# A change to a kernel

A Trainium2 kernel in raw Bass. Each change is traced through the code before it is run; then its result is given, and at the end why.

## The inputs

From the reference program:

~~~python
D_MODEL = 1024
BATCH = 1
SEQ = 256
DEPTH = 2
ATT_HEADS = 8
ATT_QK_DIM = 64
ATT_V_DIM = 2 * ATT_QK_DIM
ATT_QK_WIDTH = ATT_HEADS * 2 * ATT_QK_DIM
ATT_WIDTH = ATT_HEADS * ATT_V_DIM
ROPE_THETA = 10000.0
Q_BLOCK = 128
CONV_WIDTH = 1024
CONV_KERNEL = 31
DN_HEADS = 8
DN_HEAD_DIM = 128
DN_WIDTH = DN_HEADS * DN_HEAD_DIM
DN_SHORT_CONV = 4
DN_CHUNK = 64
N_BRANCHES = 3
RMS_EPS = 1e-6
LN_EPS = 1e-5
IN_WIDTHS = (ATT_QK_WIDTH, ATT_QK_WIDTH, ATT_WIDTH, ATT_WIDTH,
             2 * CONV_WIDTH, CONV_WIDTH,
             DN_WIDTH, DN_WIDTH, DN_WIDTH, DN_WIDTH, DN_HEADS, DN_HEADS,
             N_BRANCHES * D_MODEL)
IN_DIM = sum(IN_WIDTHS)
_first_inputs = first_inputs
_narrow_inputs = first_inputs
CTX_LEN = 256
GRID_W = 64
N_HEADS = 8
N_KV_HEADS = 2
KV_GROUP = N_HEADS // N_KV_HEADS
HEAD_DIM = 128
ATTN_WIDTH = N_HEADS * HEAD_DIM
KV_WIDTH = N_KV_HEADS * HEAD_DIM
ROPE_AXIS_DIM = HEAD_DIM // 2
HYENA_WIDTH = D_MODEL // 2
HYENA_PROJ = 3 * HYENA_WIDTH
def setup_inputs(seed=0):
    out = dict(first_inputs(seed))
    for name, value in second_inputs(seed + 1).items():
        if name != "x":
            out[name + "_2"] = value
    return out
def setup_inputs(seed=0):
    import zlib
    import numpy as np
    out = dict(_drawn_inputs(seed))
    spreads = {}
    factors = {'ctx_2': 5.777,
     'b_mod_2': 5.959,
     'norm_mix_2': 3.162,
     'q_norm_2': 8.0,
     'k_norm_2': 8.0,
     'conv_b_2': 8.0,
     'filt_b1_2': 3.381,
     'filt_b2_2': 4.342,
     'filt_freq_2': 6.013,
     'norm_ffn_2': 2.822}
    for name, (base, spread) in spreads.items():
        noise = np.random.default_rng([zlib.crc32(name.encode()), seed]).standard_normal(out[name].shape)
        drawn = base * np.exp(spread * noise) if base else spread * noise
        out[name] = jnp.asarray(drawn.astype(out[name].dtype))
    for name, factor in factors.items():
        out[name] = (out[name] * factor).astype(out[name].dtype)
    return out
~~~

## The kernel

This version passes the check below. Parts that the changes do not touch are left out, as marked.

~~~python
import math
import numpy as np
import concourse.bass as bass
from concourse import mybir
from contextlib import ExitStack
P = 128
D = 1024
KD = D // P
T = 256
NT = T // P
DEPTH = 2
HEADS = 8
# ... lines 13 to 23 left out
TWO_PI = 2.0 * math.pi
# ... lines 25 to 29 left out
MOD_COLS = 32
MOD_TILES = P // MOD_COLS
# ... lines 32 to 127 left out
EARLY_CZ = 4
# ... lines 129 to 140 left out
MOD_PARTS = [(0, 3), (3, 5), (5, 6)]
# ... lines 142 to 157 left out
    both = []
    for row, turn, out in zip(spread(rows, len(outs)), spread([None] + turns[:-1], len(outs)), outs):
        both += turn + row + [out]
    both = [x for x in both if x] + turns[-1:]
# ... lines 162 to 177 left out
def branch_gates(l):
    gates = [("d_out", l, i) for i in range(0, 2 * KD, 2)]
# ... lines 180 to 188 left out
def chunk_order():
# ... lines 190 to 209 left out
    for l in range(DEPTH):
# ... lines 211 to 224 left out
        for half in range(FF_PARTS[l]):
            add("gu", max(2, 2 * KF * half // FF_PARTS[l]), 2 * KF * (half + 1) // FF_PARTS[l])
            add("down", KD * half, KD * (half + 1))
# ... lines 228 to 230 left out
ORDER = chunk_order()
MOD_TURNS = [("modt", l, i) for l in range(DEPTH) for i in range(MODS)]
CHUNK = {x: j for j, x in enumerate(ORDER)}
DRAINED, count = {}, 0
# ... lines 235 to 242 stand in the diff
        return 2 * KD if i % 2 == 0 else 0
    if name == "v2":
        return 2 * KD if i == 0 else 0
    if name == "oh" and i % 2:
        return KH
    return {"down": KF // FF_PARTS[l], "mod": 4 * KD, "modt": 0}.get(name, KD)
def is_split(name, l, i):
    if name == "oa" and l == 0:
        return i % 2 == 0
    return name not in ("mod", "modt")
# ... lines 253 to 258 stand in the diff
    t = s = 0
    for j, (name, l, i) in enumerate(ORDER):
        n = n_tiles(name, l, i)
        last = j + {"v": 1, "v2": 3}.get(name, 0)
        stream += [last] * n
# ... lines 264 to 276 left out
        before = (t // TILES - RING + 1) * TILES
# ... lines 278 to 284 left out
PIECES = piece_table()
def held_steps():
    held = {}
    for l in range(DEPTH):
        parts = KD * FF_PARTS[l]
        groups = [[("d_out", l, i) for i in range(1, 2 * KD, 2)], [("w_out", l, m) for m in range(KD)],
                  [("oh", l, i) for i in range(2 * KD)], [("w_out2", l, m) for m in range(KD)],
# ... lines 292 to 298 stand in the diff
HELD = held_steps()
PIECE_OF = {piece[0]: piece for piece in PIECES}
N_TILES = sum(n_tiles(name, l, i) for name, l, i in ORDER)
N_LOADS = -(-N_TILES // (TILES * RING)) * RING
def build(nc, w_stream, params, fw4, pos, xT, ctxT, consts, out):
# ... lines 304 to 309 left out
    MUL, ADD, SUB, MAX = ALU.mult, ALU.add, ALU.subtract, ALU.max
    ctx = ExitStack()
    with ctx:
# ... lines 313 to 317 left out
        def sem(name):
            if name not in made:
                made[name] = ctx.enter_context(nc.semaphore(name))
            return made[name]
# ... lines 322 to 331 left out
        X = sb("X", KD, 2 * T)
        XL = typed("XL", START["X"], KD, 2 * T)
        H = sb("H", KD, 2 * T)
        HL = typed("HL", START["H"], KD, 2 * T)
        HH = sb("HH", KD, 2 * T, dt=F32R)
# ... lines 337 to 361 left out
        ps = ctx.enter_context(nc.psum_tensor("ps", [P, 4, 512], F32))
        ps_flat = ps[:, :, :].rearrange("p a b -> p (a b)")
# ... lines 364 to 367 left out
        def PR(name, at=0, n=1):
            a = PARAM_AT[name] + at
            return prm[:, a:a + n]
# ... lines 371 to 381 left out
        DN = cut(big, 8432, 24, T)
        CV = X[:, :, T:2 * T]
        MG = H[:, :, T:2 * T]
        AT_S = cut(at_buf, 0, 2, 2 * T)
        AT_A = cut(at_buf, 1024, 2, 2 * T)
        AT_T = cut(at_buf, 2048, 2, 2 * T)
        CVH, CVL = HH[:, :, T:2 * T], XL[:, :, T:2 * T]
# ... lines 389 to 402 left out
        BETA, G, GC, NGC, BEG, B0, B1, B2 = (ba[:, j, :].rearrange("p (c h) -> p c h", c=NT) for j in range(8))
        EXA = ba[:, 8, 0:HEADS]
# ... lines 405 to 410 stand in the diff
        N_TOK = [2 * T, T]
        Q2_ = cut(big, 0, HEADS, 2 * T)
# ... lines 413 to 416 left out
        VX = cut(big, 10240, KH, 2 * T)
# ... lines 418 to 425 left out
        MG2L = [cut(big_r, at, KH, 2 * T)[:, m, :] for at in (4096, 8192) for m in range(KH)]
        MG2H = cut(big_r, 0, KD, 2 * T)
# ... lines 428 to 433 stand in the diff
        YFT = sq.rearrange("p (a b) -> p a b", a=4)
        ANGI = cut(at_buf, 0, T).bitcast(I32)
# ... lines 436 to 443 left out
        HN_BASE1 = lambda l: 6 * l
# ... lines 445 to 449 left out
        DQ_N, DK_N, ATT_N, DO_N = (0, 1), (2, 3), 4, 5
# ... lines 451 to 454 left out
        DK_FIRST = 22
# ... lines 456 to 462 stand in the diff
        def in_place(i):
            return by_log(i) and i % 6 != ATT_N
        def x_done(i, m=KD - 1):
            name, l = {1: ("w_out", 0), 2: ("w_out", 1), 4: ("w_out2", 0), 5: ("down", 0), 6: ("w_out2", 1), 7: ("down", 1)}[i]
            return TAKE[name, l, m + (KD * (FF_PARTS[l] - 1) if name == "down" else 0)] + 1
# ... lines 468 to 488 left out
        def _(pool):
            links = [0]
            def link(ins):
                links[0] += 1
                ins.then_inc(sem("pool_link"), 1)
                pool.wait_ge(sem("pool_link"), links[0])
# ... lines 495 to 497 left out
            def ahead(j):
                while split[0] < len(PIECES) and PIECES[split[0]][4] <= HELD.get(j, j):
                    t, n, place, reader, step, who, count = PIECES[split[0]][:7]
                    split[0] += 1
                    if who:
                        continue
                    cols = slice(t % TILES * P, (t % TILES + n) * P)
                    slot = t // TILES % RING
                    pool.wait_ge(sem("high_ready"), split[0])
                    pool.tensor_tensor(ring_lo[:, slot, cols], ring[:, slot, cols],
                                       ring_hi[:, place * P:(place + n) * P].bitcast(F32), SUB).then_inc(sem(LOW_READY[0]), 1)
            def drained(name, l, i):
                ahead(CHUNK[name, l, i])
                pool.wait_ge(sem("drained"), DRAINED[name, l, i])
            def zero_conv_pad():
                pool.memset(U[:, :, 0:CONV_K - 1], 0.0).then_inc(sem("conv_pad"), 1)
            def conv_gate(l):
                for m in range(KD):
                    a, g = taken("ag", l, 2 * m), taken("ag", l, 2 * m + 1)
                    drained("ag", l, 2 * m + 1)
                    pool.tensor_tensor(U[:, m, CONV_K - 1:], take[:, a, 0:T], take[:, g, 0:T], MUL)\
                        .then_inc(sem("take_used"), 2)
            def times_z(name, l, m, branch, high, low):
                drained(name, l, m)
# ... lines 522 to 524 left out
                pool.tensor_tensor(low[:, m, :], branch[:, m, :], high[:, m, :].bitcast(F32), SUB).then_inc(sem("take_used"), 1)
            def merge(name, l, m, first):
                g, y = taken(name, l, 2 * m), taken(name, l, 2 * m + 1)
                drained(name, l, 2 * m + 1)
                if first:
                    pool.tensor_tensor(MG[:, m, :], take[:, g, 0:T], take[:, y, 0:T], MUL).then_inc(sem("take_used"), 2)
                else:
                    link(pool.tensor_tensor(take[:, y, 0:T], take[:, g, 0:T], take[:, y, 0:T], MUL))
                    pool.tensor_tensor(MG[:, m, :], MG[:, m, :], take[:, y, 0:T], ADD).then_inc(sem("take_used"), 2)
            def add_to_x(name, l, n, first=0):
                for m in range(KD):
                    drained(name, l, first + m)
                    pool.tensor_tensor(X[:, m, 0:n], X[:, m, 0:n], take[:, taken(name, l, first + m), 0:n], ADD)\
                        .then_inc(sem("take_used"), 1)
            for l in range(DEPTH):
# ... lines 540 to 543 left out
                if l == 0:
                    pool.wait_ge(sem("lam_dots"), 1)
# ... lines 546 to 552 stand in the diff
                ahead(CHUNK["az", l, 2])
                pool.wait_ge(sem("hn_done"), HN_BASE1(l) + ATT_N + 1)
                for m in range(KD):
                    times_z("az", l, m, QK, AOH, AOL)
                for m in range(KD):
                    merge("a_out", l, m, False)
                for m in range(KD):
                    y = taken("d_out", l, 2 * m + 1)
                    drained("d_out", l, 2 * m + 1)
                    link(pool.tensor_tensor(take[:, y, 0:T], DGATE[:, m, :], take[:, y, 0:T], MUL))
                    pool.tensor_tensor(MG[:, m, :], MG[:, m, :], take[:, y, 0:T], ADD).then_inc(sem("take_used"), 1)
# ... lines 564 to 567 left out
            for l in range(DEPTH):
                n = N_TOK[l]
                for h in range(HEADS if l == DEPTH - 1 else 0):
# ... lines 571 to 574 left out
                    pool.tensor_tensor(A2L[:, h, :], Q2_[:, h, 0:T], A2H[:, h, :].bitcast(F32), SUB).then_inc(sem("a2_low"), 1)
                for m in range(KD):
                    g, y = taken("oa", l, 2 * m), taken("oa", l, 2 * m + 1)
                    drained("oa", l, 2 * m + 1)
                    pool.tensor_tensor(MG2[m][:, 0:n], take[:, g, 0:n], take[:, y, 0:n], MUL).then_inc(sem("take_used"), 2)
                for m in range(KD):
                    g, y = taken("oh", l, 2 * m), taken("oh", l, 2 * m + 1)
                    drained("oh", l, 2 * m + 1)
                    link(pool.tensor_tensor(take[:, y, 0:n], take[:, g, 0:n], take[:, y, 0:n], MUL))
                    pool.tensor_tensor(MG2[m][:, 0:n], MG2[m][:, 0:n], take[:, y, 0:n], ADD).then_inc(sem("take_used"), 2)
                add_to_x("w_out2", l, n)
                per = KF // FF_PARTS[l]
                for part in range(FF_PARTS[l]):
                    for i in range(per):
                        j = 2 * (part * per + i) + 1
                        drained("gu", l, j)
                        pool.tensor_tensor(AF[l][:, i, :], AF[l][:, i, :], take[:, taken("gu", l, j), 0:n], MUL)\
# ... lines 592 to 594 left out
        def _(act):
            split = [0]
            def ahead(j):
                while split[0] < len(PIECES) and PIECES[split[0]][4] <= HELD.get(j, j):
                    t, n, place, reader, step, who, count = PIECES[split[0]][:7]
                    split[0] += 1
                    cols = slice(t % TILES * P, (t % TILES + n) * P)
                    slot = t // TILES % RING
                    act.wait_ge(sem(f"weights{slot}"), 16 * (t // TILES // RING + 1))
                    if reader is not None:
                        act.wait_ge(sem("chunk_ready"), reader + 1)
                    act.activation(ring_hi[:, place * P:(place + n) * P], ring[:, slot, cols], ACT.Copy)\
                        .then_inc(sem("high_ready"), 1)
            def ready(j):
                ahead(j)
                act.wait_ge(sem("chunk_ready"), j + 1)
                return pg[:, j % 4, :]
            def drain(j, dst, func=ACT.Copy, n=T):
                act.activation(dst, ready(j)[:, 0:n], func).then_inc(sem("drained"), 1)
            def to_take(name, l, i, func=ACT.Copy, n=T):
# ... lines 615 to 618 left out
                drain(CHUNK[name, l, i], take[:, q % 4, 0:n], func, n)
            def drain_fill(items):
                for name, l, i in items:
                    if name == "mod":
                        k = MODS * l + i
                        if k >= 2:
                            act.wait_ge(sem("drained"), DRAINED[MOD_TURNS[k - 2]])
                        act.activation(mod_rows[:, i % 2, :], ready(CHUNK[name, l, i]), ACT.Copy).then_inc(sem("drained"), 1)
                    elif name == "modt":
                        drain(CHUNK[name, l, i], mod[:, l, 4 * i:4 * i + 4, :].rearrange("p a b -> p (a b)"), n=8)
                    elif name == "dz":
# ... lines 630 to 641 stand in the diff
                if 12 * l + j >= 2:
                    act.wait_ge(sem("hconv"), 12 * l + j - 1)
                s0 = (j % 2) * 2
                act.activation(hraw[:, s0:s0 + ns, 1:T + 1],
                               ready(CHUNK["hy2", l, j])[:, 0:n].rearrange("p (s t) -> p s t", s=ns), ACT.Copy)\
                    .then_inc(sem("drained"), 1)
# ... lines 648 to 650 left out
            def inverse_root(dst, sums, eps, scale, done):
                roots[0] += 1
                act.activation(dst, sums, ACT.Ln, bias=eps, scale=scale).then_inc(sem("log_root"), 1)
                act.wait_ge(sem("log_root"), roots[0])
                act.activation(dst, dst, ACT.Exp, scale=-0.5).then_inc(sem(done), 1)
# ... lines 656 to 680 left out
            def modulate(i, l, which):
                n = N_NORM[i]
                act.wait_ge(sem("mod_done"), len(MOD_PARTS) * l + which + 1)
# ... lines 684 to 697 left out
                    .then_inc(sem("hn_sq"), 1)
# ... lines 699 to 703 left out
                    act.wait_ge(sem("hn_done"), i)
# ... lines 705 to 710 left out
                    act.activation(hn[:, 0:cols], ps_flat[:, 0:cols], ACT.Sqrt, bias=eps6, scale=scale).then_inc(sem("hn_rms"), 1)
            def filter_sin(l, k):
                act.wait_ge(sem("f_arg"), 3 * l + k + 1)
                act.activation(HQ[0:64, :], RR[0:64, 0, :], ACT.Sin).then_inc(sem("f_sin"), 1)
            def filter_spectrum(l):
                act.wait_ge(sem("kf_ready"), l + 1)
                act.activation(KFT, ps[:, :, :], ACT.Copy).then_inc(sem("kf_done"), 1)
# ... lines 718 to 756 left out
            def delta(l, u):
                i = 4 * l + u
                gaps = unit_gaps(l, u)
                def fill():
                    drain_fill(whole(next(gaps)))
# ... lines 762 to 782 left out
                act.activation(DN[:, 2 * u:2 * u + 2, :], ps[:, 3, :].rearrange("p (a b) -> p a b", a=2), ACT.Copy).then_inc(sem("d_out"), 1)
# ... lines 784 to 792 left out
            for l in range(DEPTH):
# ... lines 794 to 826 left out
                        act.activation(MGQ, DN[:, 0:8, :], ACT.Square).then_inc(sem("hn_sq"), 2)
                    if j == 18:
                        act.wait_ge(sem("dn_silu"), 24 * l + 16)
                        act.activation(sq.rearrange("p (a b) -> p a b", a=8), DN[:, 8:16, :], ACT.Square).then_inc(sem("hn_sq"), 2)
# ... lines 831 to 837 left out
                act.activation(EXA, PR("dn_a_log", l * HEADS, HEADS), ACT.Exp).then_inc(sem("exp_a"), 1)
                row, turn = mods(l, "gates")
                drain_fill([("cz", l, 0), ("cz", l, 1)])
# ... lines 841 to 844 left out
                for m in range(KD):
                    if m == KD // 2:
                        drain_fill([("cz", l, 2)])
                    act.activation(CV[:, m, :], CV[:, m, :], ACT.Silu, bias=PR("conv_ln_b", l * KD + m),
                                   scale=PR("conv_ln_w", l * KD + m)).then_inc(sem("ln_silu"), 1)
                drain_fill([turn, ("cz", l, 3)])
# ... lines 851 to 869 left out
                act.wait_ge(sem("d_out"), 4 * (l + 1))
                if l == DEPTH - 1:
                    act.dma_start(W4[0:64, :], fw4[0]).then_inc(sem("w4_loaded"), 16)
                hn_square(DN[:, 0:8, :])
                gates = branch_gates(l)
                drain_fill(gates[:1])
# ... lines 876 to 902 stand in the diff
                        if k == KD // 2:
                            drain_fill(norm_mods(1, "after"))
# ... lines 905 to 924 left out
            def gated(name, l, i, m, which):
# ... lines 926 to 932 left out
                ins.then_inc(sem("drained"), 1)
            for l in range(DEPTH):
# ... lines 935 to 937 left out
                for j in range(2):
                    drain(CHUNK["k2", l, j], K2_[:, j, :], n=2 * T)
                drain_fill(norm_mods(mix_norm[l], "turns"))
                act.wait_ge(sem("drained"), DRAINED["k2", l, 1])
# ... lines 942 to 947 left out
                        act.wait_ge(sem("drained"), DRAINED["q2", l, j])
# ... lines 949 to 983 left out
                for i in range(2 * KD):
                    drain_fill([("oh", l, i)])
# ... lines 986 to 995 left out
                def hidden_high(i):
                    act.wait_ge(sem("take_used"), TAKE["gu", l, 2 * i + 1] + 1)
                    act.activation(AFH[l][:, i % per, :], AF[l][:, i % per, :], ACT.Copy).then_inc(sem("af_high"), 1)
                for i in range(KF):
                    drain(CHUNK["gu", l, 2 * i], AF[l][:, i % per, :], ACT.Silu, n)
# ... lines 1001 to 1009 left out
                    if i % per == per - 1:
                        hidden_high(i)
                        act.wait_ge(sem("mod_done"), len(MOD_PARTS) * (l + 1))
# ... lines 1013 to 1020 left out
        def _(dve):
            links = [0]
            def link(ins):
# ... lines 1024 to 1030 stand in the diff
                c3 = TWO_PI - c1 - c2
                link(dve.tensor_scalar(tmp, arg, 1.0 / TWO_PI, shift / TWO_PI, MUL, ADD))
                link(dve.tensor_scalar(tmp, tmp, magic, None, ADD))
# ... lines 1034 to 1044 stand in the diff
                if i == 0:
                    dve.wait_ge(sem("loaded"), 32)
                    dve.wait_ge(sem("first_tables"), 16)
                dve.wait_ge(sem("norm_rms"), i + 1)
                for k in range(KD):
                    dve.scalar_tensor_tensor((H if dst is None else dst)[:, k, 0:n], X[:, k, 0:n], PR(gain, at + k),
# ... lines 1051 to 1056 left out
            def low_part(i, k):
                n = N_NORM[i]
                dve.wait_ge(sem("h_high"), KD * SPLIT_NORMS.index(i) + k + 1)
                dve.tensor_tensor(HL[:, k, 0:n], H[:, k, 0:n], HH[:, k, 0:n].bitcast(F32), SUB).then_inc(sem("norm_h"), 1)
# ... lines 1061 to 1075 left out
            def norm_over(i, l, which):
                n = N_NORM[i]
                norm_sum(i)
                dve.wait_ge(sem("mod_done"), len(MOD_PARTS) * l + which + 1)
# ... lines 1080 to 1095 left out
            def head_norm(i, dst, gain, pieces=1, first=0):
                a, b = dst.shape[1] // pieces, dst.shape[2]
                dve.wait_ge(sem("hn_rms"), i + 1)
                for q in range(pieces):
                    if q:
                        yield
                    r = (ps_flat if in_place(i) else hn)[:, first + q * a * b:first + (q + 1) * a * b]
                    d = dst[:, q * a:(q + 1) * a, :]
                    if not by_log(i):
                        link(dve.reciprocal(r, r))
                    ins = dve.scalar_tensor_tensor(d, d, gain, r.rearrange("p (a b) -> p a b", a=a), MUL, MUL)
                ins.then_inc(sem("hn_done"), 1)
            def all_of(pieces):
                for piece in pieces:
                    pass
# ... lines 1111 to 1141 left out
            def attention_scores(l, it):
# ... lines 1143 to 1146 left out
                if i >= 2:
                    dve.wait_ge(sem("att_weights"), i - 1)
                s = AT_S[:, i % 2, :].rearrange("p (m k) -> p m k", m=2)[:, :, 0:e]
                mask = C("causal1", P, P) if b == 0 else C("causal1")
                dve.scalar_tensor_tensor(s, ps[:, 0:2, 0:e], QK_S,
                                         rep(mask, 2), MUL, ADD).then_inc(sem("att_masked"), 1)
                dve.wait_ge(sem("att_masked"), i + 1)
                dve.tensor_reduce(at_m[:, i % 2, :], s, AX.X, MAX, negate=True).then_inc(sem("att_max"), 1)
            def attention_weights(l, it):
# ... lines 1156 to 1158 left out
                if i >= 2:
                    dve.wait_ge(sem("att_turn"), i - 1)
# ... lines 1161 to 1168 stand in the diff
                dve.wait_ge(sem("att_o"), i + 1)
# ... lines 1170 to 1175 stand in the diff
                dve.wait_ge(sem("ba_ready"), l + 1)
                link(dve.tensor_tensor(B0, BA[:, :, HEADS:], rep(PR("dn_dt_bias", l * HEADS, HEADS), NT), ADD))
                dve.scalar_tensor_tensor(B1, B0, -1.0, B0, MUL, MAX).then_inc(sem("abs_a"), 1)
            def delta_log(l):
                dve.wait_ge(sem("ln_abs"), l + 1)
                link(dve.tensor_scalar(GC, B1, 1.0, None, ADD))
                link(dve.tensor_scalar(NGC, GC, -1.0, None, ADD))
# ... lines 1183 to 1205 left out
            def pre_decay(l, u):
                dve.wait_ge(sem("d_ug"), 4 * l + u + 1)
                dve.tensor_tensor(q4(DTS[u % 2]), q4(ps[:, 0, :]), rep(C("later"), 4), ADD).then_inc(sem("d_dt"), 1)
# ... lines 1209 to 1305 left out
            dve.tensor_reduce(lam[:, 0:4], lqp.rearrange("p (a d) -> p a d", a=4), AX.X, ADD).then_inc(sem("lam_dots"), 1)
# ... lines 1307 to 1313 left out
            def rope(i, qk, cos, sin):
# ... lines 1315 to 1321 left out
                dve.tensor_tensor(qk, cut(at_buf, 0, 2, T), turned, ADD).then_inc(sem("rope"), 1)
            split = [0]
            def ahead(j):
                while split[0] < len(PIECES) and PIECES[split[0]][4] <= HELD.get(j, j):
                    t, n, place, reader, step, who, count = PIECES[split[0]][:7]
                    split[0] += 1
                    if not who:
                        continue
                    cols = slice(t % TILES * P, (t % TILES + n) * P)
                    slot = t // TILES % RING
                    dve.wait_ge(sem("high_ready"), split[0])
                    dve.tensor_tensor(ring_lo[:, slot, cols], ring[:, slot, cols],
                                      ring_hi[:, place * P:(place + n) * P].bitcast(F32), SUB).then_inc(sem(LOW_READY[1]), 1)
            def modulation(l, part):
                first, end = (x * KD for x in MOD_PARTS[part])
                dve.wait_ge(sem("drained"), DRAINED["modt", l, end * P // 512 - 1])
                bias = PR("b_mod", l * N_MOD * KD + first, end - first)
                ins = dve.tensor_tensor(mod[:, l, first:end, :], mod[:, l, first:end, :], wide(bias, 2), ADD)
                if part < 2:
                    link(ins)
# ... lines 1342 to 1355 stand in the diff
                for half in range(2):
                    ins = dve.tensor_tensor(VTK[:, 2 * half:2 * half + 2, :], ps[:, 2 * half:2 * half + 2, :],
                                            DECAY.rearrange("p (a b) -> p a b", a=NT), MUL)
                ins.then_inc(sem("h4_done"), 1)
            for l in range(DEPTH):
# ... lines 1361 to 1367 left out
                last = conv31(l, KD - 2)
                for t in range(CONV_EARLY):
                    next(last)
                for j in range(0, 24, 2):
# ... lines 1372 to 1384 left out
                    if j == LN_MEAN:
                        dve.wait_ge(sem("ln_mean"), l + 1)
                        dve.scalar_tensor_tensor(CV, rep(ps[:, 0, 0:T], KD), -1.0 / D, CV, MUL, ADD).then_inc(sem("ln_centered"), 1)
                dve.wait_ge(sem("tables"), 32)
                half_norm(l, DK_N, 0, 8, 1.0)
                dve.wait_ge(sem("ln_rms"), l + 1)
# ... lines 1391 to 1399 stand in the diff
                        attention_out(l, it - LAG - 1)
                    if it == 0:
                        delta_log(l)
                    if it == GATES_AT + 1:
                        delta_decay(l)
                    if it == 16:
# ... lines 1406 to 1423 stand in the diff
                        filter_decay(0)
                    dve.wait_ge(sem("mg_high"), KD * l + m + 1)
                    dve.tensor_tensor(MGL[:, m, :], MG[:, m, :], MGH[:, m, :].bitcast(F32), SUB).then_inc(sem("mg_low"), 1)
# ... lines 1427 to 1444 left out
            def hyena_conv(l, j):
                n, ns = N_TOK[l], N_SEQ[l]
                dve.wait_ge(sem("drained"), DRAINED["hy2", l, j])
                s0 = (j % 2) * 2
                dst = (X0, X1, VX)[j // 4][:, j % 4, 0:n].rearrange("p (s t) -> p s t", s=ns)
# ... lines 1450 to 1462 left out
            for l in range(DEPTH):
# ... lines 1464 to 1493 left out
                for s in range(ns):
# ... lines 1495 to 1513 left out
                    dve.tensor_tensor(X0L[:, :, s * T:(s + 1) * T], X0P, high.bitcast(F32), SUB).then_inc(sem("hyena"), 1)
                for m in range(KD):
                    if l == DEPTH - 1:
                        ahead(CHUNK["oh", l, 2 * m + 1])
                    dve.wait_ge(sem("mg2_high"), KD * l + m + 1)
                    dve.tensor_tensor(MG2L[m][:, 0:n], MG2[m][:, 0:n], MG2H[:, m, 0:n].bitcast(F32), SUB).then_inc(sem("mg2_low"), 1)
                norm_over(ffn_norm[l], l, 1)
                if l == 1:
                    modulation(1, 2)
# ... lines 1523 to 1529 stand in the diff
                    ahead(CHUNK["gu", l, 2 * i + 1])
                    dve.wait_ge(sem("af_high"), KF * l + i + 1)
                    dve.tensor_tensor(AFL[l][:, c, :], AF[l][:, c, :], AFH[l][:, c, :].bitcast(F32), SUB).then_inc(sem("af_low"), 1)
            for m in range(KD):
                ahead(CHUNK["down", DEPTH - 1, m])
            norm(7, "norm_final", 0)
        @block.tensor
        def _(pe):
# ... lines 1538 to 1557 left out
            def bank_free(j):
                if j >= 4:
# ... lines 1560 to 1562 left out
                    else:
                        pe.wait_ge(sem("drained"), DRAINED[name, l, i])
# ... lines 1565 to 1571 left out
            def chunk_parts(name, l, i, k, rhs, n, arrived=None):
# ... lines 1573 to 1576 left out
                for c in range(k):
# ... lines 1578 to 1583 left out
                    elif name == "mod":
                        part = slice(c % MOD_TILES * MOD_COLS, (c % MOD_TILES + 1) * MOD_COLS)
# ... lines 1586 to 1593 left out
                ins.then_inc(sem("chunk_ready"), 1)
            def turn_rows(l, i):
# ... lines 1596 to 1599 left out
                pe.wait_ge(sem("drained"), DRAINED["mod", l, i])
                for q in range(4):
                    ins = pe.matmul(pg[:, j % 4, 2 * q:2 * q + 2], mod_rows[:, i % 2, q * P:(q + 1) * P], C("sel"), start=True, stop=True)
                ins.then_inc(sem("chunk_ready"), 1)
# ... lines 1604 to 1612 left out
            def fill(items):
                for item in items:
                    if item[0] == "part":
                        if not started:
                            started.append(parts_by_name(*item[1]))
                        next(started[0])
                    elif item[0] == "modt":
                        turn_rows(*item[1:])
                    else:
                        for chunk_of in started or [parts_by_name(*item)]:
                            for part in chunk_of:
                                pass
                        started.clear()
            def parts_by_name(name, l, i):
                if name == "mod":
                    return chunk_parts(name, l, i, KD, None, 512)
                n = N_TOK[l] if name in ("hy2", "oa", "oh") else T
                if i % 2 == 0 or name in ("cz", "az", "dz", "hy2"):
                    return chunk_parts(name, l, i, KD, parts_of(HH, HL, n), n)
                if name in ("c_out", "a_out", "d_out"):
                    z, src = {"c_out": ("cz", parts_of(CVH, CVL, T)), "a_out": ("az", parts_of(AOH, AOL, T)),
                              "d_out": ("dz", parts_of(DNH, DNL, T))}[name]
# ... lines 1635 to 1640 stand in the diff
                if name == "oh":
                    return chunk_parts(name, l, i, KH, parts_of(X0H, X0L, n), n)
# ... lines 1643 to 1645 left out
            def filter_step(l, step):
                if step < 3:
                    if step == 0:
                        lhsT, rhs = PR("filt_w1", l * 64, 64)[0:33], C("zT")[0:33]
                        if l == 0:
                            pe.wait_ge(sem("hn_done"), HN_BASE1(1) + DO_N + 1)
                        else:
                            pe.wait_ge(sem("norm_rms"), ffn_norm[0] + 1)
                    else:
                        lhsT, rhs = PR(f"filt_w{step + 1}", l * 64, 64)[0:64], HQ[0:64, :]
                        pe.wait_ge(sem("f_sin"), 3 * l + step)
                    pe.matmul(ps[0:64, 1, 0:T], lhsT, rhs, start=True, stop=True).then_inc(sem("f_ready"), 1)
                elif step == 3:
                    pe.wait_ge(sem("f_sin"), 3 * l + 3)
                    pe.wait_ge(sem("w4_loaded"), 16 * (l + 1))
                    for half in range(2):
                        for tt in range(NT):
                            ins = pe.matmul(ps[:, 2 * half + tt, :], HQ[0:64, tt * P:(tt + 1) * P],
                                            W4[0:64, half * HY:(half + 1) * HY], start=True, stop=True)
                    ins.then_inc(sem("h4_ready"), 1)
                else:
                    pe.wait_ge(sem("h4_done"), l + 1)
                    for ft in range(4):
                        for q in range(4):
                            table = C("dft_fwd") if q < 2 else DFT_BWD
                            ins = pe.matmul(ps[:, ft, :], table[:, (q % 2) * N_FFT + ft * P:(q % 2) * N_FFT + (ft + 1) * P], VTK[:, q, :], start=q == 0, stop=q == 3)
                    ins.then_inc(sem("kf_ready"), 1)
# ... lines 1673 to 1682 left out
            def head_norm(i, cols, squares=sq.rearrange("p (a b) -> p a b", b=T)):
                pe.wait_ge(sem("hn_sq"), i + 1)
                for b in range(cols // 512):
                    ins = pe.matmul(ps[:, b, :], ones, squares[:, 2 * b:2 * b + 2, :], start=True, stop=True)
                ins.then_inc(sem("hn_ss"), 1)
# ... lines 1688 to 1702 left out
                ins.then_inc(sem("chunk_ready"), 1)
            def attention_scores(l, it):
                i = 2 * HEADS * l + it
                h, b = it // 2, it % 2
                e = P * (b + 1)
                if i >= 1:
                    pe.wait_ge(sem("att_masked"), i)
                for m in range(2):
                    r = slice(m * QK_DIM, (m + 1) * QK_DIM)
                    ins = pe.matmul(ps[:, m, 0:e], QK[r, h, b * P:(b + 1) * P], QK[r, HEADS + h, 0:e],
                                    start=True, stop=True)
                ins.then_inc(sem("att_scores"), 1)
            def attention_turn(l, it):
                i = 2 * HEADS * l + it
                pe.wait_ge(sem("att_weights"), i + 1)
# ... lines 1718 to 1732 left out
            def half_norm(l, norms, half, squares):
                i = HN_BASE1(l) + norms[half]
                pe.wait_ge(sem("hn_sq"), HN_BASE1(l) + norms[1] + 1)
                if half or norms is DK_N:
                    pe.wait_ge(sem("hn_done"), i)
# ... lines 1738 to 1740 left out
            def delta_gates(l):
# ... lines 1742 to 1750 left out
                pe.wait_ge(sem("hn_done"), HN_BASE1(l) + DK_N[1] + 1)
# ... lines 1752 to 1771 left out
            def delta_pre(l, u, step):
                i = 4 * l + u
                dst = ps[:, 0 if u else step, :]
# ... lines 1775 to 1777 left out
                        pe.wait_ge(sem("hn_rms"), HN_BASE1(l) + ATT_N + 1)
# ... lines 1779 to 1830 left out
                            pe.wait_ge(sem("d_out"), i)
# ... lines 1832 to 1877 left out
            for l in range(DEPTH):
# ... lines 1879 to 1892 left out
                        pe.wait_ge(sem("drained"), DRAINED["qk", l, 15])
# ... lines 1894 to 1930 left out
                fill(delta_fill(l)[0])
                for step in range(4):
                    delta_pre(l, 0, step)
                fill(delta_fill(l)[1])
                delta_turn(l, 0)
                for u in range(UNITS):
                    delta(l, u)
# ... lines 1938 to 1948 stand in the diff
            fill(norm_mods(2, "turns"))
            norm(3)
# ... lines 1951 to 1975 left out
            for l in range(DEPTH):
# ... lines 1977 to 1982 left out
                for j in range(8):
# ... lines 1984 to 1986 left out
                    if j == 5:
                        pe.wait_ge(sem("hn_rms"), i + 1)
# ... lines 1989 to 1994 left out
                        pe.wait_ge(sem("hn_rms"), i + 2)
# ... lines 1996 to 1999 left out
                        pe.wait_ge(sem("hn_done"), i + (1 if jj == 0 else 2 if jj < 3 else 3))
                        if jj == 0:
                            pe.wait_ge(sem("hn_rms"), i + 3)
# ... lines 2003 to 2064 left out
def lay_out(inp):
# ... lines 2066 to 2075 left out
    rest = {(name, l): tiles_of(a[key][l]) for name, key in names.items() for l in range(DEPTH)}
# ... lines 2077 to 2174 left out
~~~

## The check

Each version is built for the chip and then run in the instruction-level simulator with its race detector on. The run must end, and the outputs must be finite and agree with the reference within bounds. A version can fail by a data race, a semaphore race, a deadlock, NaN or inf, wrong values, a read of memory that it has not written, or a refusal by the build. The simulator fills memory that was never written with NaN and refuses most reads of bytes that still belong to an earlier tile.

## Change 1, to the kernel above

~~~diff
--- before.py
+++ after.py
@@ -235,8 +235,8 @@
 for x in ORDER:
     count += x[0] != "dn"
     DRAINED[x] = count
-TAKEN = [x for x in ORDER if x[0] in ("ag", "cz", "c_out", "az", "a_out", "w_out", "oa", "oh", "w_out2", "down")
-         or (x[0] in ("gu", "d_out") and x[2] % 2)]
+TAKEN = [x for x in ORDER if x[0] in ("ag", "c_out", "az", "a_out", "w_out", "oa", "oh", "w_out2", "down")
+         or (x[0] in ("gu", "d_out") and x[2] % 2) or (x[0] == "cz" and x[2] >= EARLY_CZ)]
 TAKE = {x: q for q, x in enumerate(TAKEN)}
 def n_tiles(name, l, i):
     if name == "v":
@@ -253,6 +253,8 @@
 def vector_splits(name, l, i):
     if name == "d_out":
         return i % 2 and i > 1
+    if name == "w_out" and i == 0:
+        return True
     return l == DEPTH - 1 and (name in ("w_out2", "down") or (name == "oh" and i >= 3))
 def piece_table():
     ends, readers, pieces, stream = [], [], [], []
@@ -292,7 +294,7 @@
                   [("down", l, i) for i in range(parts - KD, parts)]]
         for group in groups:
             last = CHUNK[group[-1]]
-            need = [piece[4] for piece in PIECES if piece[8] <= last]
+            need = [piece[4] for piece in PIECES if piece[8] <= last + (group[0][0] == "d_out")]
             start = max([CHUNK[group[-3]]] + need)
             held.update({j: start for j in range(start, last + 1)})
     return held
@@ -405,6 +407,8 @@
         BA = ps[:, 3, 256:288].rearrange("p (c n) -> p c n", c=NT)
         BA_ROWS, BA_T = ps[0:16, 3, 0:T], rstd[0:16, 0:T]
         GCS = ps[:, 3, 288:304].rearrange("p (c h) -> p c h", c=NT)
+        EARLY_Z = [ps[:, 2, 0:T], ps[:, 2, T:2 * T]]
+        AT_W = ps[:, 2, T:2 * T]
         GATES_AT = 1
         QK_S = QK_DIM ** -0.5
         DN_S = P ** -0.5
@@ -428,6 +432,7 @@
         W4 = cut(at_buf, 0, 2 * HY)
         HQ = cut(at_buf, 1024, T)
         RR = cut(at_buf, 1280, 3, T)
+        F_ARG, F_TURNS, F_REST = RR[0:64, 1, :], ps[0:64, 2, 0:T], ps[0:64, 3, 0:T]
         KFT = cut(cst, 0, 4, HY)
         PROD = cut(at_buf, 0, 2, HY)
         VFT = hn[:, :].rearrange("p (a b) -> p a b", a=4)
@@ -456,7 +461,7 @@
         LAST_SILU = 16
         MGQ = H[:, :, T:2 * T]
         ROPES_AFTER = [[0], [1], [2], [3, 4]]
-        FILTER_1 = [0, 2, 4, 6, 7]
+        FILTER_1 = [6, 12, 3, 9, 13]
         FILTER_2 = [0, 1, 2, 3, 4]
         def by_log(i):
             return i < HN_BASE2[0]
@@ -546,7 +551,7 @@
                     pool.memset(sc[:, :, 2:MOD_COLS], 0.0).then_inc(sem("c_pad"), 1)
                 ahead(CHUNK["cz", l, 3])
                 pool.wait_ge(sem("ln_silu"), KD * (l + 1))
-                for m in range(KD):
+                for m in range(EARLY_CZ, KD):
                     times_z("cz", l, m, CV, CVH, CVL)
                 for m in range(KD):
                     merge("c_out", l, m, True)
@@ -630,12 +635,21 @@
                         drain(CHUNK[name, l, i], CV[:, i, :], ACT.Silu)
                     elif name == "d_out" and i % 2 == 0:
                         drain(CHUNK[name, l, i], DGATE[:, i // 2, :], ACT.Sigmoid)
+                    elif name == "cz" and i < EARLY_CZ:
+                        early_z(l, i)
                     elif name in ("cz", "az"):
                         to_take(name, l, i, ACT.Silu)
                     elif name == "hy2":
                         hyena_in(l, i)
                     else:
                         to_take(name, l, i, ACT.Copy if i % 2 else ACT.Sigmoid, N_TOK[l] if name in ("oa", "oh") else T)
+            def early_z(l, i):
+                ahead(CHUNK["cz", l, i])
+                if i < 2:
+                    act.wait_ge(sem("hn_done"), HN_BASE1(l) + DK_N[1] + 1)
+                else:
+                    act.wait_ge(sem("cz_parts"), EARLY_CZ * l + i - 1)
+                drain(CHUNK["cz", l, i], EARLY_Z[i % 2], ACT.Silu)
             def hyena_in(l, j):
                 n, ns = N_TOK[l], N_SEQ[l]
                 ahead(CHUNK["hy2", l, j])
@@ -876,27 +890,35 @@
                 hn_root(HN_BASE1(l) + DO_N, 2048, 1.0 / P)
                 drain_fill(gates[1:6])
                 for m in range(KD):
-                    act.wait_ge(sem("dn_whole"), KD * l + m + 1)
+                    if m < KD - 1:
+                        act.wait_ge(sem("dn_whole"), (KD - 1) * l + m + 1)
+                    else:
+                        act.wait_ge(sem("hn_done"), HN_BASE1(l) + DO_N + 1)
                     act.activation(DNH[:, m, :], DN[:, m, :], ACT.Copy).then_inc(sem("dn_high"), 1)
                     if m == KD // 2 - 1:
                         drain_fill(gates[6:7])
+                if l == DEPTH - 1:
+                    filter_sin(0, 0)
                 drain_fill(gates[7:])
                 if l == DEPTH - 1:
-                    act.wait_ge(sem("hn_done"), HN_BASE1(l) + DO_N + 1)
                     act.dma_start(hn[:, :], consts[:, N_KEPT:]).then_inc(sem("filter_tables"), 16)
                 def merged_high(m):
                     act.wait_ge(sem("take_used"), TAKE["d_out", l, 2 * m + 1] + 1)
                     act.activation(MGH[:, m, :], MG[:, m, :], ACT.Copy).then_inc(sem("mg_high"), 1)
                 for m in range(KD):
+                    if l == DEPTH - 1 and m in (0, 3):
+                        ahead(CHUNK["d_out", l, 2 * m + 1])
+                        filter_sin(0, 1 if m == 0 else 2)
+                    if l == DEPTH - 1 and m == KD - 1:
+                        merged_high(m - 1)
+                        ahead(CHUNK["d_out", l, 2 * m + 1])
+                        filter_spectrum(0)
                     drain_fill([("d_out", l, 2 * m + 1)])
-                    if m:
+                    if 0 < m < KD - 1 or m and l < DEPTH - 1:
                         merged_high(m - 1)
-                    if l == DEPTH - 1 and m + 1 in FILTER_1[1:4]:
-                        filter_sin(0, FILTER_1.index(m + 1) - 1)
                 merged_high(KD - 1)
                 if l == DEPTH - 1:
                     act.dma_start(X[:, :, T:2 * T], ctxT).then_inc(sem("ctx_loaded"), 16)
-                    filter_spectrum(0)
                 updates(l + 1, lambda m: to_take("w_out", l, m))
                 if l == 0:
                     for k in range(KD):
@@ -1024,7 +1046,8 @@
                 links[0] += 1
                 ins.then_inc(sem("dve_link"), 1)
                 dve.wait_ge(sem("dve_link"), links[0])
-            def within_pi(dst, arg, n, tmp, shift=0.0):
+            def within_pi(dst, arg, n, tmp, shift=0.0, rest=None):
+                rest = dst if rest is None else rest
                 magic = 1.5 * 2.0 ** 23
                 c1 = 6.28125
                 c2 = math.floor((TWO_PI - c1) * 2.0 ** 22) / 2.0 ** 22
@@ -1034,11 +1057,11 @@
                 link(dve.tensor_scalar(tmp, tmp, -magic, None, ADD))
                 link(dve.scalar_tensor_tensor(dst, tmp, -c1, arg, MUL, ADD))
                 link(dve.scalar_tensor_tensor(dst, tmp, -c2, dst, MUL, ADD))
-                link(dve.scalar_tensor_tensor(dst, tmp, -c3, dst, MUL, ADD))
+                link(dve.scalar_tensor_tensor(rest, tmp, -c3, dst, MUL, ADD))
                 if shift:
-                    link(dve.tensor_scalar(dst, dst, shift, None, ADD))
+                    link(dve.tensor_scalar(rest, rest, shift, None, ADD))
                 lim = 3.1415925
-                return dve.tensor_scalar(dst, dst, lim, -lim, ALU.min, MAX)
+                return dve.tensor_scalar(dst, rest, lim, -lim, ALU.min, MAX)
             def norm(i, gain, at, dst=None):
                 n = N_NORM[i]
                 norm_sum(i)
@@ -1161,8 +1184,8 @@
                 r = at_l[:, i % 2, :]
                 link(dve.reciprocal(r, r))
                 link(dve.tensor_scalar(r[:, 1:2], r[:, 1:2], lam[:, 4 + l:5 + l], None, MUL))
-                link(dve.tensor_scalar(AT_A[:, i % 2, 0:e], AT_S[:, i % 2, 0:e], r[:, 0:1], None, MUL))
-                dve.scalar_tensor_tensor(AT_A[:, i % 2, 0:e], AT_S[:, i % 2, T:T + e], r[:, 1:2], AT_A[:, i % 2, 0:e], MUL, ADD)\
+                link(dve.tensor_scalar(AT_W[:, 0:e], AT_S[:, i % 2, 0:e], r[:, 0:1], None, MUL))
+                dve.scalar_tensor_tensor(AT_A[:, i % 2, 0:e], AT_S[:, i % 2, T:T + e], r[:, 1:2], AT_W[:, 0:e], MUL, ADD)\
                     .then_inc(sem("att_weights"), 1)
             def attention_out(l, it):
                 i = 2 * HEADS * l + it
@@ -1170,6 +1193,14 @@
                 dve.tensor_copy(QK[:, it // 2, (it % 2) * P:(it % 2 + 1) * P], ps[:, 3, 0:P]).then_inc(sem("att_out"), 1)
             def half_norm(l, norms, half, rows, gain):
                 all_of(head_norm(HN_BASE1(l) + norms[half], DN[:, rows + 4 * half:rows + 4 * half + 4, :], gain, 1, 1024))
+            def early_z(l, m):
+                z = EARLY_Z[m % 2]
+                dve.wait_ge(sem("ln_silu"), KD * l + m + 1)
+                dve.wait_ge(sem("drained"), DRAINED["cz", l, m])
+                dve.tensor_tensor(CVH[:, m, :], CV[:, m, :], z, MUL).then_inc(sem("cz_high"), 1)
+                dve.wait_ge(sem("cz_high"), EARLY_CZ * l + m + 1)
+                link(dve.tensor_tensor(z, CV[:, m, :], z, MUL))
+                dve.tensor_tensor(CVL[:, m, :], z, CVH[:, m, :].bitcast(F32), SUB).then_inc(sem("cz_parts"), 1)
             def delta_gates(l):
                 dve.wait_ge(sem("ba_rows"), l + 1)
                 dve.tensor_copy(BA_T, BA_ROWS).then_inc(sem("ba_copied"), 1)
@@ -1342,14 +1373,13 @@
                     gain = PR(("norm_mix", "norm_ffn")[part], l * KD, KD)
                     ins = dve.scalar_tensor_tensor(gains[:, part, :, :], mod[:, l, first + KD:first + 2 * KD, :], 1.0, wide(gain, 2), ADD, MUL)
                 ins.then_inc(sem("mod_done"), 1)
-            def filters(l):
-                for k in range(3):
-                    if l == 0:
-                        ahead(CHUNK["d_out", DEPTH - 1, 2 * FILTER_1[k] + 1])
-                    dve.wait_ge(sem("f_ready"), 3 * l + k + 1)
-                    link(dve.tensor_scalar(RR[0:64, 1, :], ps[0:64, 1, 0:T], PR("filt_b", 3 * l + k)[0:64],
-                                           PR("filt_freq", 3 * l + k)[0:64], ADD, MUL))
-                    within_pi(RR[0:64, 0, :], RR[0:64, 1, :], T, RR[0:64, 2, :]).then_inc(sem("f_arg"), 1)
+            def filter_argument(l, k):
+                if l == 0:
+                    ahead(CHUNK["d_out", DEPTH - 1, FILTER_1[k]])
+                dve.wait_ge(sem("f_ready"), 3 * l + k + 1)
+                link(dve.tensor_scalar(F_ARG, ps[0:64, 1, 0:T], PR("filt_b", 3 * l + k)[0:64],
+                                       PR("filt_freq", 3 * l + k)[0:64], ADD, MUL))
+                within_pi(RR[0:64, 0, :], F_ARG, T, F_TURNS, 0.0, F_REST).then_inc(sem("f_arg"), 1)
             def filter_decay(l):
                 dve.wait_ge(sem("h4_ready"), l + 1)
                 dve.wait_ge(sem("filter_tables"), 16 * (l + 1))
@@ -1391,9 +1421,14 @@
                 dve.tensor_tensor(CV, CV, rep(ps[:, 1, 0:T], KD), MUL).then_inc(sem("ln_normed"), 1)
                 half_norm(l, DK_N, 1, 8, 1.0)
                 delta_gates(l)
+                early_z(l, 0)
+                early_z(l, 1)
                 for it in range(ATT_STEPS + LAG + 1):
                     if it < ATT_STEPS:
                         attention_scores(l, it)
+                    if it == 0:
+                        early_z(l, 2)
+                        early_z(l, 3)
                     if 1 <= it <= ATT_STEPS:
                         attention_weights(l, it - 1)
                     if it > LAG:
@@ -1406,18 +1441,24 @@
                         diagonals(l, 0)
                 for u in range(UNITS):
                     delta(l, u)
-                all_of(head_norm(HN_BASE1(l) + DO_N, DN[:, 0:8, :], PR("dn_norm_w", l)))
                 dve.wait_ge(sem("drained"), DRAINED["dz", l, KD - 1])
-                dve.wait_ge(sem("hn_done"), HN_BASE1(l) + DO_N + 1)
+                dve.wait_ge(sem("hn_sq"), HN_BASE1(l) + DO_N + 1)
+                dve.tensor_tensor(DN[:, 0:8, :], DN[:, 0:8, :], CV, MUL).then_inc(sem("dn_times_z"), 1)
+                dve.wait_ge(sem("dn_times_z"), l + 1)
+                dve.wait_ge(sem("hn_rms"), HN_BASE1(l) + DO_N + 1)
                 for m in range(KD):
-                    dve.tensor_tensor(DN[:, m, :], DN[:, m, :], CV[:, m, :], MUL).then_inc(sem("dn_whole"), 1)
+                    dve.scalar_tensor_tensor(DN[:, m, :], DN[:, m, :], PR("dn_norm_w", l), ps_flat[:, m * T:(m + 1) * T], MUL, MUL)\
+                        .then_inc(sem("dn_whole" if m < KD - 1 else "hn_done"), 1)
+                if l == DEPTH - 1:
+                    for part in range(len(MOD_PARTS)):
+                        modulation(0, part)
+                    filter_argument(0, 0)
                 for m in range(KD):
                     dve.wait_ge(sem("dn_high"), KD * l + m + 1)
                     dve.tensor_tensor(DNL[:, m, :], DN[:, m, :], DNH[:, m, :].bitcast(F32), SUB).then_inc(sem("dn_ready"), 1)
                 if l == DEPTH - 1:
-                    for part in range(len(MOD_PARTS)):
-                        modulation(0, part)
-                    filters(0)
+                    filter_argument(0, 1)
+                    filter_argument(0, 2)
                 for m in range(KD):
                     ahead(CHUNK["d_out", l, min(2 * m + 3, 2 * KD - 1)])
                     if l == DEPTH - 1 and m == KD - 2:
@@ -1523,7 +1564,8 @@
                 if l == 0:
                     dve.wait_ge(sem("norm_h"), KD * (mix_norm[0] + 1))
                     modulation(1, 0)
-                    filters(1)
+                    for k in range(3):
+                        filter_argument(1, k)
                     filter_decay(1)
                 for i in range(KF):
                     c = i % (KF // FF_PARTS[l])
@@ -1635,6 +1677,8 @@
                     def multiplied(c):
                         if z == "dz":
                             pe.wait_ge(sem("dn_ready"), KD * l + c + 1)
+                        elif z == "cz" and c < EARLY_CZ:
+                            pe.wait_ge(sem("cz_parts"), EARLY_CZ * l + c + 1)
                         else:
                             pe.wait_ge(sem("take_used"), TAKE[z, l, c] + 1)
                     return chunk_parts(name, l, i, KD, src, T, multiplied if i == 1 else None)
@@ -1938,11 +1982,10 @@
                 gates = branch_gates(l)
                 fill(gates[:1])
                 head_norm(HN_BASE1(l) + DO_N, 2048)
-                fill(gates[1:])
-                for m in range(KD):
-                    fill([("d_out", l, 2 * m + 1)])
-                    if l == DEPTH - 1 and m in FILTER_1:
-                        filter_step(0, FILTER_1.index(m))
+                for x in gates[1:] + [("d_out", l, i) for i in range(1, 2 * KD, 2)]:
+                    fill([x])
+                    if l == DEPTH - 1 and x[0] == "d_out" and x[2] in FILTER_1:
+                        filter_step(0, FILTER_1.index(x[2]))
                 for m in range(KD):
                     chunk("w_out", l, m, KD, parts_of(MGH, MGL, T), T, low_ready("mg_low", KD * l) if m == 0 else None)
                 norm(l + 1)
~~~

### Trace

1. The hunks.
- `TAKEN` drops `cz` chunks 0..3; `TAKE` indices shift.
- `vector_splits`: the `w_out` 0 pieces move from Pool to DVE (`LOW_READY[1]`).
- `held_steps`: `need` reaches one chunk further for the `d_out` group.
- New views: `EARLY_Z` = `ps[:, 2, 0:T]` and `ps[:, 2, T:2T]`, `AT_W` = `ps[:, 2, T:2T]`, all in bank 2.
- `F_ARG` in SBUF, `F_TURNS` in bank 2, `F_REST` in bank 3, partitions 0:64.
- `FILTER_1` = [6, 12, 3, 9, 13], now `d_out` chunk indices.
- Pool `times_z("cz")` runs for m = 4..7 only.
- ACT `early_z`: Silu drain into bank 2; waits `hn_done`, `cz_parts`.
- ACT end of layer: `dn_whole` counts 7 per layer; `filter_sin` and `filter_spectrum` move; the `hn_done` wait before the `hn` DMA goes.
- `within_pi` gains `rest`.
- `attention_weights` uses `AT_W`.
- DVE `early_z`: `CVH`, `CVL`, `cz_high`, `cz_parts`.
- `filters` becomes `filter_argument`.
- DVE calls `early_z` around `attention_scores(l, 0)`.
- DVE delta output norm reordered; `dn_times_z`.
- PE `multiplied` waits `cz_parts`; PE filter steps interleaved by chunk index.

2. Operand legality. The Trainium skill (PSUM — Partial Sum Buffer) allows one PSUM tensor input per VectorE instruction and only 4-byte PSUM writes. In `within_pi`: `(dst, tmp, -c1, arg)` has `tmp` in PSUM, `arg` in SBUF; `(rest, tmp, -c3, dst)` reads PSUM once and writes fp32; the clamp reads `rest` alone. `early_z` reads `z` once per instruction. `attention_weights` reads `AT_W` plus SBUF. The output norm reads `ps_flat` plus `DN`. Pool gets no PSUM operand. All legal. `AT_W[:, 0:e]` has e ≤ 256, inside its 256 columns.

3. Semaphore counts. `cz_parts` and `cz_high` rise by 4 per layer: waits 4l+m+1 give 1..4 and 5..8. `dn_whole` rises by 7: m = 0..6 wait 1..7, then 8..14. For m = 7 `hn_done` must reach 6l+6, and the eighth instruction supplies the increment the removed `head_norm` gave. `dn_times_z` waits l+1. The counts agree.

4. Who held bank 2 before ACT's first drain? `half_norm` passes `first=1024`, so its roots sit in `ps_flat[:, 1024:2048]`, banks 2 and 3. `act.wait_ge(sem("hn_done"), HN_BASE1(l) + DK_N[1] + 1)` = 6l+4 is raised by DVE's `half_norm(l, DK_N, 1, ...)`, the last such reader. That precedes `early_z` on DVE and needs only `ln_rms` and `hn_rms`; whether ACT gives those before its `cz` 0 drain lies in lines left out.

5. Does ACT's write to one half of bank 2 meet DVE's access to the other half? The two `EARLY_Z` views share the bank and all quadrants, and the same skill page states that disjoint columns still collide. ACT order: drain cz0, drain cz1, Silu m = 0..3, drain cz2, Silu 4..7, turn, drain cz3.
- DVE `early_z(0)` waits `ln_silu` ≥ 8l+1, raised by an ACT instruction issued after both drains; the ScalarE queue is strict FIFO by that page, which speaks of the queue and not of completion. `early_z(1)` waits for the cz1 drain explicitly.
- Drain cz2 waits `cz_parts` ≥ 4l+1+... the expression is `EARLY_CZ * l + i - 1`, which for l = 0, i = 2 is 1. Only `early_z(0)` has finished then.
- DVE goes on to `early_z(1)`: `ln_silu` ≥ 2 and the cz1 drain are already met, so it reads and writes `ps[:, 2, T:2T]` in three instructions.
- ACT then writes `ps[:, 2, 0:T]` with no wait on `cz_parts` ≥ 2. Nothing orders the two.
- Again at i = 3: the wait is 2, ACT writes columns 256:512 while DVE `early_z(2)` works on columns 0:256 after `DRAINED["cz", l, 2]`. Neither waits on the other.
By address the accesses are disjoint and each half is correctly handed over (slot 0 reused after `cz_parts` 1, slot 1 after 2). By bank, two engines touch bank 2 unordered, twice per layer. This is a bank conflict in the printed lines.

6. Deadlock in this exchange? Drain cz2 needs `early_z(0)`, which needs Silu 0, earlier on ACT. `early_z(2)` follows `attention_scores(l, 0)`, which needs PE's first scores; drain cz3 needs only `cz_parts` 2. PE's placement of the `cz` chunks is left out. No cycle in printed lines.

7. `AT_W` against `EARLY_Z[1]`. `attention_weights(l, 0)` comes at it = 1, after `early_z(3)`, whose last instruction reads the same bytes and is not linked. Between them stand `delta_log(l)` with its own waits and links, `attention_scores(l, 1)` with `dve.wait_ge(sem("att_masked"), i + 1)` and two `link` calls on later instructions; no wait names `cz_parts`. Between trips, `att_turn` ≥ i−1 covers only trip i−2, so the write of trip i follows the read of trip i−1 through the links alone. A possible same-engine write-after-read, weaker than step 5. PE's use of bank 2 in `attention_turn` is left out; the output uses `ps[:, 3, 0:P]`, scores use banks 0 and 1.

8. Output norm. The multiply by `CV` waits `hn_sq` ≥ 6l+6, so ACT's Square has read `DN`. The roots are in `ps_flat` since `in_place(5)` holds. `dn_times_z` and `hn_rms` order the eight scalings. The product z·gain·r commutes, so values hold to rounding. The `hn` DMA follows the m = 7 wait on `hn_done` on ACT's queue, which replaces the removed wait.

9. Filter steps on PE. Order: gate 6 gives step 0, gate 12 step 1, chunk 3 step 2, chunk 9 step 3, chunk 13 step 4, provided `branch_gates` keeps the even list. Step 0 waits `hn_done` ≥ 12; DVE reaches that needing `hn_rms` only, which ACT gives before `gates[1:6]`. ACT drains gates 2, 4 and 6, waits `dn_whole`, drains gate 8 at m = 3: PE fills it after step 0, satisfiable. Step 1 waits `f_sin` 1, and PE fills gate 14 only afterwards; ACT runs `filter_sin(0, 0)` before `gates[7:]`, needing `f_arg` 1, which DVE gives before its `dn_high` waits. Chunk 1 needs `dn_ready`, given before `filter_argument(0, 1)`. ACT m = 0 waits `f_arg` 2, needing step 1; m = 3 waits `f_arg` 3, needing step 2 after chunk 3. `filter_spectrum` at m = 7 needs step 4 after chunk 13, which needs `filter_decay(0)` at DVE's m = 6, after `mg_high` 6, given by `merged_high(5)` at ACT's m = 6. The chain closes. The `ahead` and `piece_table` arithmetic and the `modulation(0, ·)` drains are left out.

10. `F_TURNS`, `F_REST`. DVE writes banks 2 and 3 after `f_ready`, which follows `hn_done` 12, so the roots are consumed. PE step 3 writes all banks after `f_sin` ≥ 3l+3, which follows the last `f_arg`. For l = 1, bank users at that time are in lines left out. `merged_high` still runs once for each m: 0..5 in the loop, 6 at m = 7, then 7.

11. Weighing. Counts, operands and the filter chain hold. The unordered ACT and DVE accesses to bank 2 in step 5 exist on every schedule and arise in layer 0, before the later changes. A pass would follow only if the two halves were judged by address alone. The forecast is a data race on PSUM bank 2 between the cz2 drain and `early_z(0, 1)`.

Verdict before the run: it fails with a data race (chance of passing: 40 in 100).

### Result

The version failed with a data race.

~~~text
PsumBankConflict: PSUM bank conflict (core 0): Activation WRITE(ps) and the earlier DVE READ(ps) both use PSUM bank 6, partitions 0-31, and nothing orders them: the earlier instruction is DVE instruction #409 and engine Activation is only synchronized with DVE instructions through #408.
Prior Instruction I-7270 : DVE TensorTensor wait:S[drained]>=42 out=[dt.float32r@HH_set+768:[[4096, 128], [1, 256]]] in=[dt.float32@X_set+768:[[4096, 128], [1, 256]], dt.float32@ps_set+1280:[[2048, 128], [1, 256]]] op=AluOpType.mult  update:S[cz_high]++1
Current Instruction I-2241 : ACT Activation wait:S[chunk_ready]>=68 out=[dt.float32@ps_set+1024:[[2048, 128], [1, 256]]] in=[dt.float32@pg_set+1536:[[2048, 128], [1, 256]], 0, 1, 0] func=ActivationFunctionType.Silu  update:S[drained]++1
~~~

## Trying a fix

Step 5 found it: ACT's write at `ps_set+1024` is the `cz` 2 drain, and DVE #409, reading `ps_set+1280`, opens `early_z(0, 1)`. Bank 2 must change hands by pairs; the same slip between `cz` 3 and `early_z(l, 2)` is mended too.

~~~diff
--- before.py
+++ after.py
@@ -649,5 +649,5 @@
                     act.wait_ge(sem("hn_done"), HN_BASE1(l) + DK_N[1] + 1)
                 else:
-                    act.wait_ge(sem("cz_parts"), EARLY_CZ * l + i - 1)
+                    act.wait_ge(sem("cz_parts"), EARLY_CZ * l + 2)
                 drain(CHUNK["cz", l, i], EARLY_Z[i % 2], ACT.Silu)
             def hyena_in(l, j):
@@ -1197,5 +1197,5 @@
                 z = EARLY_Z[m % 2]
                 dve.wait_ge(sem("ln_silu"), KD * l + m + 1)
-                dve.wait_ge(sem("drained"), DRAINED["cz", l, m])
+                dve.wait_ge(sem("drained"), DRAINED["cz", l, m + 1 - m % 2])
                 dve.tensor_tensor(CVH[:, m, :], CV[:, m, :], z, MUL).then_inc(sem("cz_high"), 1)
                 dve.wait_ge(sem("cz_high"), EARLY_CZ * l + m + 1)
~~~

ACT drains 2 and 3 only after `early_z(l, 1)`, whose needs precede drain 2 on ACT; DVE starts `early_z(l, 2)` only after drain 3, which `early_z(l, 3)` awaited anyway. So both conflicts close, with little risk of a cycle. Counts stay unchanged. The main risk is a hidden second conflict: `AT_W` also lies in bank 2, and the bank that `attention_turn` uses is not printed; later filter views add some. Chance of passing: 72 in 100.

The patched version failed with a data race.

~~~text
PsumBankConflict: PSUM bank conflict (core 0): DVE WRITE(ps) and the earlier PE WRITE(ps) both use PSUM bank 6, partitions 0-31, and nothing orders them: the earlier instruction is PE instruction #1784 and engine DVE is only synchronized with PE instructions through #1759. Two engines may not access one 2048-byte PSUM bank within the same 32-partition quadrant at the same time, reads included and whether or not their bytes overlap (here partitions 0-127 on PE and 0-127 on DVE): the bank is one single-ported RAM per partition and the hardware does not arbitrate. On trn2 the NEFF runs to completion and NRT reports TRAINIUM_NC_ERROR_TYPE_PSUM_COLLISION (NRT_EXEC_COMPLETED_WITH_ERR, code 1004), a colliding read can return corrupted data and a colliding Activation or DVE write is mostly dropped; measured for every pairing of a PE write, an Activation read or write and a DVE read or write in one block, clean across quadrants and across banks. Order the two with a semaphore wait, or put them on different banks. (neuron-cc's scheduler fences such pairs, in a pass concourse does not run; Tile
~~~

### A second try, on top of the first

The first fault is gone; one that it hid now shows. PE #1784 wrote bank 6 (`ps` bank 2), and DVE, synchronized with PE only through #1759, writes it unordered; the message is cut before both instructions. The writer on all 128 DVE partitions is likely `AT_W`, the PE one `attention_turn`, whose bank is left out: step 7 noted both. `attention_weights` at trip i waits `att_turn` for i-1 turns, through trip i-2, so turn i-1 may be running; that count hands over `AT_A`, with two slots, whereas `AT_W` has one bank. `early_z` precedes the first `att_weights`, so no turn meets it. A tighter wait would also need left-out turn readers ordered. Scores, outputs and this bank occupy all four banks, so only the partial product returns to its `AT_A` slot.

~~~diff
--- before.py
+++ after.py
@@ -409,5 +409,4 @@
         GCS = ps[:, 3, 288:304].rearrange("p (c h) -> p c h", c=NT)
         EARLY_Z = [ps[:, 2, 0:T], ps[:, 2, T:2 * T]]
-        AT_W = ps[:, 2, T:2 * T]
         GATES_AT = 1
         QK_S = QK_DIM ** -0.5
@@ -1185,6 +1184,6 @@
                 link(dve.reciprocal(r, r))
                 link(dve.tensor_scalar(r[:, 1:2], r[:, 1:2], lam[:, 4 + l:5 + l], None, MUL))
-                link(dve.tensor_scalar(AT_W[:, 0:e], AT_S[:, i % 2, 0:e], r[:, 0:1], None, MUL))
-                dve.scalar_tensor_tensor(AT_A[:, i % 2, 0:e], AT_S[:, i % 2, T:T + e], r[:, 1:2], AT_W[:, 0:e], MUL, ADD)\
+                link(dve.tensor_scalar(AT_A[:, i % 2, 0:e], AT_S[:, i % 2, 0:e], r[:, 0:1], None, MUL))
+                dve.scalar_tensor_tensor(AT_A[:, i % 2, 0:e], AT_S[:, i % 2, T:T + e], r[:, 1:2], AT_A[:, i % 2, 0:e], MUL, ADD)\
                     .then_inc(sem("att_weights"), 1)
             def attention_out(l, it):
~~~

The two weight instructions become those of the passing version, with `AT_A` slots guarded by the old `att_turn` count and the link between them, so DVE leaves bank 2 during the attention trips. No count changes. What remains is the untested later part, including the reordered output norm, the moved filter steps with their views in banks 2 and 3, the shifted `TAKE` indices and the moved `w_out` pieces. The trace's chain for them closes where printed, which favours a pass. Chance of passing: 76 in 100.

The patched version passed the check.

The pass confirms the pairwise handover of bank 2 and bears out taking `AT_W` out of it; that the PE writer was `attention_turn` remains a guess at left-out lines. The patch cures both conflicts, and was not run on a chip. It gives up the `AT_W` part of the change and the overlap of `cz` 2 with `early_z(l, 1)` and of `cz` 3 with `early_z(l, 2)`. No other printed place needs mending. The second try says too much with "DVE leaves bank 2 during the attention trips": `early_z(l, 2)` and `early_z(l, 3)` still use that bank at `it == 0`, before the first `att_weights` of the layer.

## Why change 1 failed

The deciding rule is from the Trainium skill (PSUM — Partial Sum Buffer): two engines on one bank × quadrant collide even on disjoint columns. The starting kernel sent all `cz` chunks through `to_take` and kept the partial product of the attention weights in `AT_A`, so neither used bank 2.

The second fault falls under the same rule, now between PE and DVE. A count that hands over a buffer of two slots lets the producer run one trip ahead of the consumer. It therefore does not order scratch placed in a single bank that the consumer's engine also writes.

By that page a chip raises `PSUM_COLLISION` and can return wrong reads or drop writes when the accesses overlap in time (not run).

The trace in hindsight. Step 5 decided the first failure and named the reported pair; its i = 3 conflict was not reached before the patch removed it. The message settles step 11's doubt: for two engines in PSUM the checker judges by bank and partition quadrant, not address.

False: step 6, "drain cz3 needs only `cz_parts` 2"; `ready` also waits `chunk_ready`. Step 9, "`mg_high` 6"; at l = 1, m = 5 the wait is 8 + 5 + 1 = 14. Three more claims are too narrow. Step 4, "needs only `ln_rms` and `hn_rms`": DVE also waits `tables` first. Step 7, "through the links alone": the `att_masked` wait of `attention_scores` also stands between trips, except before the last. Step 9, "needing `hn_rms` only": DVE also waits `DRAINED["dz", l, KD - 1]`, `hn_sq` and `dn_times_z`.

Step 7 weighed `AT_W` mainly as a same-engine hazard and left PE's use of bank 2 open; the second failure likely came from that open question. No run reported its same-engine worries. The patched version takes `AT_W` out of bank 2, so its pass does not settle them. Steps 4, 6, 7, 9 and 10 rested partly on left-out lines.

To carry over. When a double buffer shared by two engines is placed in PSUM, check whether both halves lie in one bank and quadrant. If so, each engine's accesses must be ordered against the other's accesses to both halves, not only to the half being reused, or the halves must go to different banks or quadrants. Check scratch moved into PSUM the same way, against every engine that uses its bank.
